# A change to a kernel

A Trainium2 kernel in raw Bass. Each change is traced through the code before it is run; then its result is given, and at the end why.

## The inputs

From the reference program:

~~~python
D_MODEL = 1024
BATCH = 1
SEQ = 256
DEPTH = 1
GRID_W = 64
CTX_LEN = 256
RMS_EPS = 1e-6
N_MOD = 6
NA_HEADS = 8
NA_HEAD_DIM = 64
NA_WIDTH = NA_HEADS * NA_HEAD_DIM
WIN_ROWS = 8
WIN_COLS = 16
NA_QCB = 16
NA_KCB = 32
HG_HEADS = 4
HG_DK = 128
HG_DV = 128
HG_KEY_WIDTH = HG_HEADS * HG_DK
HG_WIDTH = HG_HEADS * HG_DV
HG_CHUNK = 64
GQA_Q_HEADS = 8
GQA_KV_HEADS = 2
GQA_HEAD_DIM = 64
GQA_Q_WIDTH = GQA_Q_HEADS * GQA_HEAD_DIM
GQA_KV_WIDTH = GQA_KV_HEADS * GQA_HEAD_DIM
GQA_BLOCK = 128
ROPE_THETA = 10000.0
N_BRANCHES = 3
BRANCH_W = 512
N_GROUPS = 4
EXPERTS_PER_GROUP = 4
N_EXPERTS = N_GROUPS * EXPERTS_PER_GROUP
TOP_K = 2
EXPERT_HIDDEN = 512
IN_SPLITS = (NA_WIDTH, NA_WIDTH, NA_WIDTH,
             HG_KEY_WIDTH, HG_KEY_WIDTH, HG_KEY_WIDTH, HG_WIDTH, HG_WIDTH,
             GQA_Q_WIDTH, GQA_KV_WIDTH, GQA_KV_WIDTH,
             D_MODEL, D_MODEL, D_MODEL)
kernel_name = 'hybrid_na_hgrn2_gqa_hmoe_dit'
_drawn_inputs = setup_inputs
def setup_inputs(seed: int = 0) -> dict:
    key = jax.random.key(seed)
    ks = iter(jax.random.split(key, 32))
    d = D_MODEL
    def nrm(shape, s):
        return jax.random.normal(next(ks), shape, jnp.float32) * s
    return {
        'x': nrm((BATCH, SEQ, d), 1.0),
        'c': nrm((BATCH, d), 1.0),
        'ctx': nrm((BATCH, CTX_LEN, d), 1.0),
        'c_ctx': nrm((d,), 1.0),
        'w_ada': nrm((DEPTH, d, N_MOD * d), 0.5 * d ** -0.5),
        'b_ada': nrm((DEPTH, N_MOD * d), 0.02),
        'g_mix': 1.0 + nrm((DEPTH, d), 0.1),
        'g_ffn': 1.0 + nrm((DEPTH, d), 0.1),
        'w_in': nrm((DEPTH, d, IN_COLS), d ** -0.5),
        'na_rpb': nrm((DEPTH, NA_HEADS, 2 * WIN_ROWS - 1, 2 * WIN_COLS - 1), 0.1),
        'hg_lb_logits': nrm((DEPTH, 2, HG_KEY_WIDTH), 1.0),
        'hg_norm_g': 1.0 + nrm((DEPTH, HG_DV), 0.1),
        'gqa_qnorm_g': 1.0 + nrm((DEPTH, GQA_HEAD_DIM), 0.1),
        'gqa_knorm_g': 1.0 + nrm((DEPTH, GQA_HEAD_DIM), 0.1),
        'w_branch': nrm((DEPTH, N_BRANCHES, BRANCH_W, d), BRANCH_W ** -0.5),
        'w_out': nrm((DEPTH, d, d), d ** -0.5),
        'w_group_router': nrm((DEPTH, d, N_GROUPS), d ** -0.5),
        'b_group_router': nrm((DEPTH, N_GROUPS), 0.01),
        'w_expert_router': nrm((DEPTH, d, N_EXPERTS), d ** -0.5),
        'b_expert_router': nrm((DEPTH, N_EXPERTS), 0.01),
        'w_exp_gate': nrm((DEPTH, N_EXPERTS, d, EXPERT_HIDDEN), d ** -0.5),
        'w_exp_up': nrm((DEPTH, N_EXPERTS, d, EXPERT_HIDDEN), d ** -0.5),
        'w_exp_down': nrm((DEPTH, N_EXPERTS, EXPERT_HIDDEN, d), EXPERT_HIDDEN ** -0.5),
        'g_final': 1.0 + nrm((d,), 0.1),
    }
def setup_inputs(seed=0):
    import zlib
    import numpy as np
    out = dict(_drawn_inputs(seed))
    spreads = {}
    factors = {'b_ada': 3.642,
     'g_mix': 2.972,
     'na_rpb': 8.0,
     'hg_norm_g': 4.031,
     'gqa_qnorm_g': 8.0,
     'gqa_knorm_g': 8.0,
     'b_group_router': 53.874,
     'b_expert_router': 64.0,
     'g_ffn': 4.481}
    for name, (base, spread) in spreads.items():
        noise = np.random.default_rng([zlib.crc32(name.encode()), seed]).standard_normal(out[name].shape)
        drawn = base * np.exp(spread * noise) if base else spread * noise
        out[name] = jnp.asarray(drawn.astype(out[name].dtype))
    for name, factor in factors.items():
        out[name] = (out[name] * factor).astype(out[name].dtype)
    return out
~~~

## The kernel

This version passes the check below. Parts that the changes do not touch are left out, as marked.

~~~python
import numpy as np
import concourse.bass as bass
from concourse import mybir
from concourse.alu_op_type import AluOpType as ALU
from contextlib import ExitStack
F32 = mybir.dt.float32
I32 = mybir.dt.int32
I8 = mybir.dt.int8
ACT = mybir.ActivationFunctionType
AX = mybir.AxisListType
P = 128
D = 1024
KD = D // P
L = 256
NT = L // P
GRID = 64
ROWS = L // GRID
WR, WC = 8, 16
HD = 64
NH = 8
HGH = 4
NE = 16
# ... lines 23 to 27 left out
CAP = 64
PAIRS = NE // 2
MAXPASS = L // CAP
# ... lines 31 to 38 left out
FSLOTS = 3
SLOTS = 10
SLOT = 4096
# ... lines 42 to 46 left out
MIXES = 4
MIX_K = KD // MIXES
# ... lines 49 to 52 left out
def group_fills(name):
    if name in ("ff", "fb", "hi", "nk", "nv"):
        n = 4
    elif name[:2] in ("br",):
        n = 4
    else:
        n = 2
    return [(name, i, "dve" if name[:2] in ("br", "ou") else "act") for i in range(n)]
# ... lines 61 to 67 stand in the diff
PARTS = 4
PART_K = KD // PARTS
PARTS_AFTER = ("hq", "hg", "hi", "nk", "nq", "nv", "gq", "gkv")
def fill_no(name, i=0):
    return [f[:2] for f in FILLS].index((name, i))
# ... lines 73 to 77 left out
FILLER = [n for n in range(fill_no("gq"), fill_no("br0"))]
FILLER_AT = {i: [] for i in range(STEPS)}
for _i, _n in enumerate(FILLER):
    FILLER_AT[_i * STEPS // len(FILLER)].append(_n)
G_STEP = [i for i in range(STEPS) if fill_no("gkv", 1) in FILLER_AT[i]][0]
# ... lines 83 to 89 stand in the diff
for _i in range(STEPS):
    if _i == 2 * 4:
        SHARED += [("gqT", 0), ("gqT", 1), ("gkT", 0)]
    SHARED += [("ada", g) for g in ada_in_step(_i)]
    SHARED += [("pT", 2 * _i), ("pT", 2 * _i + 1)]
def shared_no(name, i=0):
    return SHARED.index((name, i))
def build(nc, d):
    ctx = ExitStack()
    with ctx:
        TOTAL = 55521
        sb = ctx.enter_context(nc.sbuf_tensor("sb", [P, TOTAL], F32))
        banks = [ctx.enter_context(nc.psum_tensor(f"bank{i}", [P, 512], F32)) for i in range(8)]
        proj = banks[0:3]
        shared = banks[3:5]
        score = banks[5:7]
        pv_bank = banks[7]
        route_bank = (banks[7], banks[6])
        def at(start, *dims):
            n = int(np.prod(dims))
            v = sb[:, start:start + n]
            if len(dims) == 2:
                v = v.rearrange("p (a b) -> p a b", b=dims[1])
            if len(dims) == 3:
                v = v.rearrange("p (a b c) -> p a b c", b=dims[1], c=dims[2])
            return v
        slot = [at(i * SLOT, SLOT) for i in range(9)]
        A0 = FSLOTS * SLOT
        na_k = at(A0, 4, 2 * L)
# ... lines 119 to 126 stand in the diff
        gkv = at(A0 + 11264, 4, 256)
        B0 = A0 + 3 * SLOT
        hT = at(B0, KD, 2 * L)
        F0 = B0 + 4096
        T_lat = at(F0, 8, L)
        forget = at(F0, 2, 8, L)
        ada_mix.append(at(F0, KD, 512))
        sq = at(F0 + SLOT, KD, 512)
        F_ctx = at(F0 + 2048, 8, L)
        Kc = at(F0 + 4096, 8, L)
        kcn = at(F0 + 6144, 8, L)
        gates = at(F0 + 2048, 3 * KD, L)
        o_sb, o_tmp = at(F0, 4, L), at(F0 + 1024, 4, L)
        b_rows = at(F0, 4, 512)
        C0 = F0 + 8192
        rstd_row = at(C0, 512)
        QR = at(C0 + 1024, 4, L)
        row5 = at(C0 + 1024, D)
# ... lines 145 to 151 stand in the diff
        k_rot = at(C0 + 6656, NT, 128)
        h_sb = at(C0, KD, P)
        g_last = at(C0 + 4096, D)
        he = at(C0 + 5120, EH)
        sl = at(C0 + 5632, EH)
        heT = at(C0 + 6656, KH, P)
        y_sb = at(C0 + 7168, D)
        S0 = at(C0 + 7168, 8, P)
        row2 = at(C0 + 7168, D)
        bT = at(C0 + 8192, 4, L)
        na_q = at(C0 + 9216, 4, L)
        aT = na_q
        slot.append(at(C0 + 8192, SLOT))
        gq = at(C0 + 10240, NT, 512)
        gqT = at(C0 + 11264, 4, L)
        cT = gqT
        gkT = at(C0 + 12288, 512)
        S_now = [at(C0 + 12288 + 256 * i, NT, P) for i in range(2)]
        normed, xg, sq_out = at(2 * SLOT, NT, D), at(2 * SLOT + 2048, NT, 512), (at(2 * SLOT + 3072, 1024), slot[8][:, 0:1024])
        y_back = at(SLOT, 2 * NT, D)
        E0 = C0 + 12800
# ... lines 173 to 184 left out
        cvec = keep(KD * 32, KD, 32)
# ... lines 186 to 189 left out
        warm = keep(1)
# ... lines 191 to 196 left out
        zeros = at(C0 + 512, 256)
        ones_now = at(C0 + 768, P)
# ... lines 199 to 213 left out
        xT = [[at(C0 + 6144, 4, P), at(C0 + 6656, 4, P)],
              [at(C0 + 12288, 4, P), sb[:, pos[0] - 2 * NT * P:pos[0]].rearrange("p (a b) -> p a b", b=P)]]
        ada_part = [xn[:, i, :] for i in range(2)]
        ada_sum = {g: at(F0 + 4096 + 512 * i, 512) for i, g in enumerate(ROW_GROUPS)}
        ada_sum.update({6: at(C0 + 11264, 512), 7: at(C0 + 11776, 512), 8: at(C0 + 12288, 512),
# ... lines 219 to 225 stand in the diff
        x_in = [sem(f"x_in{i}") for i in range(4)]
        mix_in, ff_in = [sem(f"mix_in{i}") for i in range(MIXES)], [sem(f"ff_in{i}") for i in range(4)]
        first_in = sem("first_small_in")
        mix_ready, mix_out = sem("mix_ready"), sem("mix_out")
        sq_by = {"act": sem("sq_by_act"), "dve": sem("sq_by_dve")}
        c_in, small_in, bias_in, masks_in, xnat_in, glast_in = [sem(n) for n in (
            "c_in", "small_in", "bias_in", "masks_in", "xnat_in", "glast_in")]
# ... lines 233 to 237 left out
        shared_ready, shared_out = sem("shared_ready"), sem("shared_out")
        rms_ready, rms_root, c_ready = sem("rms_ready"), sem("rms_root"), sem("c_ready")
        h_ready = sem("h_ready")
        ones_set = sem("ones_set")
# ... lines 242 to 248 stand in the diff
        scores_ready, max_ready, exp_ready = sem("scores_ready"), sem("max_ready"), sem("exp_ready")
        norm_ready, pv_ready, pv_out = sem("norm_ready"), sem("pv_ready"), sem("pv_out")
        sig_gates = sem("sig_gates")
        brow_in = sem("brow_in")
# ... lines 253 to 275 left out
        block = ctx.enter_context(nc.Block())
        def wait_emptied(eng, n):
            who, count_ = emptied(n)
            eng.wait_ge(out_by[who], count_)
        def ada_place(g):
# ... lines 281 to 286 stand in the diff
                sp.dma_start(slot[s], d["expert_w"][bass.ds(row, 1), :, :].rearrange("a p n -> p (a n)")
                             if not isinstance(row, int) else d["expert_w"][row, :, :]).then_inc(w_in_[s], 16)
            def load_half(s, row, h):
                cols = slice(2048 * h, 2048 * h + 2048)
                sp.dma_start(slot[s][:, cols], d["expert_w"][row, :, cols]).then_inc((w_in_, w_in_late)[h][s], 16)
# ... lines 292 to 308 left out
            for i in range(4):
                sp.dma_start(hT[:, 2 * i:2 * i + 2, :], d["xcT"][:, 2 * i:2 * i + 2, :]).then_inc(x_in[i], 16)
            for g in range(MIXES):
                sp.dma_start(ada_mix[g].rearrange("p a b -> p (a b)"), d["ada_mix"][g, :, :]).then_inc(mix_in[g], 16)
                cols = slice(1024 * g, 1024 * g + 1024)
                sp.dma_start(slot[0][:, cols], d["front_w"][0, :, cols]).then_inc(ff_in[g], 16)
                if g == 1:
                    sp.dma_start(small[:, SMALL_FIRST:SMALL], d["small_w"][:, SMALL_FIRST:SMALL]).then_inc(small_in, 16)
            sp.dma_start(masks[:, :, :], d["level_masks"]).then_inc(masks_in, 16)
            for n, name in enumerate(FRONT):
# ... lines 319 to 322 left out
                if name == "gate5":
# ... lines 324 to 326 left out
                    sp.wait_ge(shared_out, shared_no("ada", 11) + 1)
                    load_half(7, 2, 0)
                cols = SLOT // 2 if name == "gkv" else SLOT
                s = SLOT_OF[n]
                sp.dma_start(slot[s][:, 0:cols], d["front_w"][n, :, 0:cols]).then_inc(w_in_[s], 16)
# ... lines 332 to 342 left out
            sp.wait_ge(shared_out, shared_no("pT", 2 * STEPS - 1) + 1)
# ... lines 344 to 347 left out
            sp.wait_ge(shared_out, shared_no("ada", 11) + 1)
# ... lines 349 to 370 left out
            for i in (1, 0):
                for t in range(NT):
                    cols = slice(512 * i, 512 * i + 512)
                    sp.wait_ge(fin_by["act" if i == 0 else "dve"], t + 1)
                    sp.dma_start(d["out"][t * P:t * P + P, cols], normed[:, t, cols]).then_inc(stored, 16)
            sp.wait_ge(stored, 16 * 2 * NT)
        @block.gpsimd
        def _(pool):
# ... lines 379 to 390 left out
            pool.wait_ge(c_ready, 1)
            for q in range(PARTS * len(POOLED)):
                g, k0 = POOLED[q // PARTS], q % PARTS * PART_K
                pool.wait_ge(ada_in[q % 2], 16 * (q // 2 + 1))
                if q == 4 * PARTS:
                    pool.wait_ge(shared_out, shared_no("kc", 3) + 1)
# ... lines 397 to 415 left out
            for x, rot, c_, s_, nh in ((gq, g_rot, qcos, qsin, NH), (gkv, k_rot, kcos, ksin, 2)):
                for t in range(NT):
                    xv = x[:, t, 0:nh * HD].rearrange("p (h a f c) -> p h a f c", a=2, f=2, c=16)
                    rv = rot[:, t, :].rearrange("p (h a f c) -> p h a f c", a=2, f=2, c=16)
                    sv = s_[:, t, :].rearrange("p (a f c) -> p a f c", a=2, f=2)
                    for f in range(2):
                        ins = pool.tensor_tensor(rv[:, :, :, f, :], xv[:, :, :, 1 - f, :],
                                                 sv[:, :, f, :].unsqueeze(1).broadcast_to([P, nh, 2, 16]), ALU.mult)
                    link(ins)
                    xh = x[:, t, 0:nh * HD].rearrange("p (h c) -> p h c", c=HD)
                    link(pool.tensor_tensor(xh, xh, c_[:, t, :].unsqueeze(1).broadcast_to([P, nh, HD]), ALU.mult))
                    link(pool.tensor_tensor(x[:, t, 0:nh * HD], x[:, t, 0:nh * HD], rot[:, t, :], ALU.add))
            kx = gkv[:, NT:4, 0:128].rearrange("p t (h c) -> p t h c", c=HD)
            gk = sm("gkn").unsqueeze(1).unsqueeze(1).broadcast_to([P, 2, 2, HD])
# ... lines 430 to 434 left out
                pool.indirect_dma_start(y_back[:, q, :], None, d["y_rows"][:, :],
                                        bass.IndirectOffsetOnAxis(slot_rows[:, q:q + 1], 0)).then_inc(y_in[q], 16)
            pool.nop()
        @block.scalar
# ... lines 439 to 451 stand in the diff
            for g in range(MIXES):
                act.wait_ge(mix_ready, g + 1)
                if g > 1:
                    act.wait_ge(shared_ready, shared_no("mix", g - 2) + 1)
                act.activation(ada_rows[:, g % 2, :], score[g % 2][:, :], ACT.Copy).then_inc(mix_out, 1)
            act.wait_ge(lb_in, 1)
            act.activation(lb_e, lb_e, ACT.Exp).then_inc(lb_ready, 1)
            def fill(n):
                name, i, who = FILLS[n]
                assert who == "act"
                ps = banks[BANK_OF[n]]
                act.wait_ge(fill_ready, n + 1)
                two = ps[:, :].rearrange("p (a b) -> p a b", a=2)
                done = out_by["act"]
                if name in ("ff", "fb"):
                    act.activation(forget[:, :, 4 * (name == "fb") + i, :], two, ACT.Sigmoid).then_inc(done, 1)
                elif name in ("hq", "hg"):
                    raw, sig = (QR, sig_q) if name == "hq" else (bT, sig_g)
                    act.activation(raw[:, 2 * i:2 * i + 2, :], two, ACT.Copy)
                    act.activation(sig[:, 2 * i:2 * i + 2, :], two, ACT.Sigmoid).then_inc(done, 1)
                elif name == "hi":
                    act.activation(v_hg[:, i, :], ps[:, :], ACT.Copy).then_inc(done, 1)
                elif name == "nk":
                    act.activation(na_k[:, i, :], ps[:, :], ACT.Copy).then_inc(done, 1)
                elif name == "nq":
                    act.activation(na_q[:, 2 * i:2 * i + 2, :], two, ACT.Copy, scale=QSCALE).then_inc(done, 1)
                elif name == "nv":
                    if i == 0:
                        act.wait_ge(silu_hg, 2)
                    act.activation(na_v[:, i, :], ps[:, :], ACT.Copy).then_inc(done, 1)
                elif name == "gq":
                    act.activation(gq[:, i, :], ps[:, :], ACT.Copy).then_inc(done, 1)
                elif name == "gkv":
                    act.activation(gkv[:, 2 * i:2 * i + 2, :], two, ACT.Copy).then_inc(done, 1)
                elif name[:4] == "gate":
                    c = 4 * int(name[4:]) + 2 * i
# ... lines 488 to 494 stand in the diff
            fill(fill_no("nv", 3))
            for i in range(2):
                act.wait_ge(shared_ready, shared_no("osq", i) + 1)
                act.activation(o_tmp[:, 2 * i:2 * i + 2, :],
                               shared[shared_no("osq", i) % 2][:, :].rearrange("p (a b) -> p a b", a=2),
                               ACT.Sqrt, bias=sm("eps"), scale=1.0 / P).then_inc(shared_out, 1)
            for i in range(STEPS):
                for e in range(2):
                    act.wait_ge(max_ready, 2 * i + e + 1)
                    if i:
                        act.wait_ge(shared_ready, shared_no("pT", 2 * i - 2 + e) + 1)
                    act.activation(probs[:, e, :], score[e][:, :], ACT.Exp, bias=nmax[:, 2 * i + e:2 * i + e + 1],
                                   accum_out=sums[:, 2 * i + e:2 * i + e + 1]).then_inc(exp_ready, 1)
                for n in FILLER_AT[i]:
                    fill(n)
                if i == G_STEP:
                    act.wait_ge(g_sum, 1)
                    act.activation(g_ms, g_ms, ACT.Sqrt, bias=sm("eps"), scale=1.0 / HD).then_inc(g_root, 1)
# ... lines 513 to 517 left out
            for t in range(NT):
                for i in range(2):
                    u = 2 * t + i
                    cols = slice(512 * i, 512 * i + 512)
# ... lines 522 to 536 left out
            act.activation(xn[:, 1, :], x_nat[:, 1, :], ACT.Copy, scale=stat[:, 1:2]).then_inc(xn_ready, 1)
# ... lines 538 to 543 left out
            def pair(n):
                act.wait_ge(gate_ready, n + 1)
                act.wait_ge(he_ready, n)
                act.activation(sl, banks[2][:, :], ACT.Silu).then_inc(silu_ready, 1)
                act.wait_ge(turned, n + 1)
                act.wait_ge(down_ready, 2 * n)
                act.activation(heT, banks[6][:, :].rearrange("p (a b) -> p a b", b=P), ACT.Copy).then_inc(heT_ready, 1)
# ... lines 551 to 586 left out
        def _(pe):
# ... lines 588 to 591 left out
            def fill(n):
                name, i, _ = FILLS[n]
                ps = banks[BANK_OF[n]]
                before = [m for m in range(n) if BANK_OF[m] == BANK_OF[n]]
                if before:
                    wait_emptied(pe, before[-1])
                g = FRONT.index(name)
                w = slot[SLOT_OF[g]]
                if i == 0:
                    take_slot(g)
                if name in ("fb", "nk"):
                    for k in range(KD):
                        ins = pe.matmul(ps[:, :], lhs(w, k, i * P), hT[:, k, :], start=(k == 0), stop=(k == KD - 1))
                elif name in ("hq", "hg", "nq") or name[:4] == "gate":
                    for c in range(2):
                        for k in range(KD):
                            ins = pe.matmul(ps[:, c * L:(c + 1) * L], lhs(w, k, (2 * i + c) * P), hT[:, k, 0:L],
                                            start=(k == 0), stop=(k == KD - 1))
                elif name in ("hi", "nv", "gq"):
                    for k in range(KD):
                        ins = pe.matmul(ps[:, :], hT[:, k, i * P:(i + 1) * P], w[:, k * 512:(k + 1) * 512],
                                        start=(k == 0), stop=(k == KD - 1))
                elif name == "gkv":
                    for c in range(2):
                        for k in range(KD):
                            t = 2 * i + c
                            ins = pe.matmul(ps[:, c * 256:(c + 1) * 256], hT[:, k, t * P:(t + 1) * P],
                                            w[:, k * 256:(k + 1) * 256], start=(k == 0), stop=(k == KD - 1))
                elif name[:2] == "br":
                    b = int(name[2])
                    src = (aT, bT, cT)[b]
                    for c in range(2):
                        for k in range(4):
                            ins = pe.matmul(ps[:, c * L:(c + 1) * L], lhs(w, k, (2 * i + c) * P, D), src[:, k, :],
                                            start=(k == 0), stop=(k == 3))
                elif name[:3] == "out":
                    for k in range(KD):
                        if name == "out0" and i == 0 and k % 2 == 0:
                            pe.wait_ge(out_by["dve"], 8 + k // 2 + 1)
                        ins = pe.matmul(ps[:, :], yT[:, k, i * P:(i + 1) * P], w[:, k * 512:(k + 1) * 512],
                                        start=(k == 0), stop=(k == KD - 1))
                ins.then_inc(fill_ready, 1)
                if name not in [f[0] for f in FILLS[n + 1:]]:
                    pe.wait_ge(fill_ready, n + 1)
                    pe.sem_inc(w_used, 1)
            def take_shared(n):
                if n >= 2:
                    pe.wait_ge(shared_out, n - 1)
# ... lines 640 to 652 stand in the diff
                pe.wait_ge(xy_ready, LEVELS + 1)
                for dr in range(2):
                    ps = take_shared(shared_no("lev8", dr))
                    for h in range(HGH):
                        kk = (X if dr else Y)[:, dr * 4 + h, dr * P:(dr + 1) * P]
                        qq = (Y if dr else X)[:, dr * 4 + h, (1 - dr) * P:(2 - dr) * P]
                        ins = pe.matmul(ps[:, h * P:(h + 1) * P], kk, qq, start=True, stop=True)
                    ins.then_inc(shared_ready, 1)
            def ctx_keys(parts):
                pe.wait_ge(kc_ready, 1)
                for q in parts:
                    dr, t = q // 2, q % 2
                    ps = take_shared(shared_no("kc", q))
                    for h in range(HGH):
                        ins = pe.transpose(ps[:, h * P:(h + 1) * P], Kc[:, dr * 4 + h, t * P:(t + 1) * P], ident)
                    ins.then_inc(shared_ready, 1)
            def ctx_state():
                pe.wait_ge(shared_out, shared_no("kc", 3) + 1)
                wait_emptied(pe, fill_no("hi", 3))
                for dr in range(2):
                    ps = take_shared(shared_no("s0", dr))
                    for h in range(HGH):
                        for t in range(NT):
                            ins = pe.matmul(ps[:, h * P:(h + 1) * P], kc_tile(dr, t, h), v_hg[:, NT + t, h * P:(h + 1) * P],
                                            start=(t == 0), stop=(t == NT - 1))
                    ins.then_inc(shared_ready, 1)
            def kc_tile(dr, t, h):
                o = F0 + 6144 + ((dr * 2 + t) * HGH + h) * P
                return sb[:, o:o + P]
            def outputs():
                pe.wait_ge(xy_ready, LEVELS + 2)
                pe.wait_ge(shared_out, shared_no("lev8", 1) + 1)
                for i in range(2):
                    ps = take_shared(shared_no("o", i))
                    for hh in range(2):
# ... lines 688 to 698 stand in the diff
            def square_sums():
                pe.wait_ge(o_sq, 1)
                for i in range(2):
                    ps = take_shared(shared_no("osq", i))
                    pe.matmul(ps[:, :], ones, o_tmp[:, 2 * i:2 * i + 2, :].rearrange("p a b -> p (a b)"),
                              start=True, stop=True).then_inc(shared_ready, 1)
            def turn_gqa():
                pe.wait_ge(gqa_ready, 1)
                for i in range(2):
                    ps = take_shared(shared_no("gqT", i))
                    for r in range(2):
                        for t in range(NT):
                            src = gq[:, t, (2 * i + r) * P:(2 * i + r + 1) * P]
                            ins = pe.transpose(ps[:, r * L + t * P:r * L + (t + 1) * P], src, ident)
                    ins.then_inc(shared_ready, 1)
                ps = take_shared(shared_no("gkT"))
# ... lines 715 to 717 left out
            def ada_turn(g):
                pe.wait_ge(ada_summed, POOLED.index(g) + 1)
                ps = take_shared(shared_no("ada", g))
# ... lines 721 to 743 left out
            def values(i):
                kind, t, c = UNITS[i]
                pe.wait_ge(shared_out, shared_no("pT", 2 * i + 1) + 1)
# ... lines 747 to 755 left out
            def mix(g):
# ... lines 757 to 759 left out
                for k in range(KD):
                    q = 32 * (k % 4)
                    ins = pe.matmul(score[g % 2][q:q + 32, :], cvec[:, k, :], ada_mix[g][:, k, :],
                                    start=(k < 4), stop=(k >= KD - 4))
                ins.then_inc(mix_ready, 1)
            def mix_turn(g):
                pe.wait_ge(mix_out, g + 1)
                ps = take_shared(shared_no("mix", g))
                for c in range(4):
# ... lines 769 to 793 stand in the diff
                    ins = pe.matmul(banks[BANK_OF[i]][:, :], lhs(slot[0], k, i * P), hT[:, k, :],
                                    start=(k == 0), stop=(k == KD - 1))
                    if k == KD - 1:
                        ins.then_inc(fill_ready, 1)
# ... lines 798 to 800 left out
            for n in range(4, fill_no("hg", 1)):
                fill(n)
            ctx_keys((0, 1))
            fill(fill_no("hg", 1))
            ctx_keys((2, 3))
            for v in range(4):
                level(v)
                fill(fill_no("hi", v))
            for v in range(4, 8):
                level(v)
                fill(fill_no("nk", v - 4))
            ctx_state()
            fill(fill_no("nq", 0))
            across()
            fill(fill_no("nq", 1))
# ... lines 816 to 820 left out
            wait_emptied(pe, fill_no("nv", 3))
            for i in range(STEPS):
                if i == 2 * 4:
                    turn_gqa()
                    pe.wait_ge(shared_out, shared_no("gkT") + 1)
# ... lines 826 to 846 left out
            def keep_warm(n):
                for _ in range(n):
                    pe.matmul(score[0][:, 0:256], ident, small[:, 0:256], start=True, stop=True)
            def turn_tokens(t, h):
                pe.wait_ge(x1_ready, 2 * t + h + 1)
                if t == 0 and h == 0:
                    pe.wait_ge(shared_out, len(SHARED))
# ... lines 854 to 926 left out
            def gate(n, pair_, m=None):
                pe.wait_ge(silu_ready, n)
                two_experts(banks[2], pair_, KD, h_sb, m=m, n=n).then_inc(gate_ready, 1)
            def up(n, pair_, m=None):
                pe.wait_ge(he_ready, n)
                two_experts(banks[3], pair_, KD, h_sb, m=m).then_inc(up_ready, 1)
# ... lines 933 to 938 left out
            def down(n, pair_, halves=range(2)):
# ... lines 940 to 942 left out
                for i in halves:
                    two_experts(banks[4 + i], pair_, KH, heT, 2048 * i).then_inc(down_ready, 1)
# ... lines 945 to 990 left out
        def _(dve):
            steps = [0]
            def link(ins):
                steps[0] += 1
                ins.then_inc(v_step, 1)
                dve.wait_ge(v_step, steps[0])
# ... lines 997 to 1004 stand in the diff
            dve.wait_ge(rms_root, 1)
            link(dve.reciprocal(rstd_row, rstd_row))
            def add_ada(g):
                n = shared_no("ada", g)
                ps = shared_wait(n)
                if g in ROW_GROUPS:
# ... lines 1011 to 1013 left out
                    dst = (row2, row5)[r // 2][:, 512 * (r % 2):512 * (r % 2) + 512]
                    dve.tensor_tensor(dst, ps[:, :], b_rows[:, r, :], ALU.add).then_inc(shared_out, 1)
                else:
                    parts, dst = ps[:, :].rearrange("p (c q) -> p c q", c=4), mod[:, 4 * g:4 * g + 4, 0]
                    dve.tensor_reduce(dst, parts, AX.X, ALU.add).then_inc(shared_out, 1)
            b_ada = sm("b_ada")
            dve.wait_ge(first_in, 16)
            for g in range(MIXES):
                ks = slice(MIX_K * g, MIX_K * g + MIX_K)
                for k in range(KD)[ks]:
                    dve.tensor_tensor(hT[:, k, :], hT[:, k, :], rstd_row, ALU.mult)
                parts = shared_wait(shared_no("mix", g))[:, :].rearrange("p (c q s) -> p c s q", c=4, q=4)[:, :, 0:2, :]
                dve.tensor_reduce(mod[:, ks, :], parts[:, 0:2], AX.X, ALU.add)
                link(dve.tensor_reduce(mod[:, KD + MIX_K * g:KD + MIX_K * g + MIX_K, :], parts[:, 2:4], AX.X, ALU.add))
                dve.sem_inc(shared_out, 1)
# ... lines 1029 to 1047 left out
            for dr in range(2):
                name = ("ff", "fb")[dr]
                for h in range(HGH):
                    j = dr * 4 + h
                    dve.wait_ge(out_by["act"], emptied(fill_no(name, h))[1])
# ... lines 1053 to 1055 left out
                keys = (X if dr else Y)[:, dr * 4:dr * 4 + 4, :]
                link(dve.tensor_scalar(keys, T_lat[:, dr * 4:dr * 4 + 4, :], -1.0, 1.0, ALU.mult, ALU.add))
                dve.tensor_scalar(Kc[:, dr * 4:dr * 4 + 4, :], F_ctx[:, dr * 4:dr * 4 + 4, :], -1.0, 1.0,
                                  ALU.mult, ALU.add)
                for h in range(HGH):
                    j = dr * 4 + h
                    dst = kcn[:, j, :]
                    if dr == 0:
                        dve.memset(dst[:, L - 1:L], 1.0)
                        ins = dve.tensor_tensor_scan(dst[:, 0:L - 1][:, ::-1], F_ctx[:, j, 1:L][:, ::-1],
                                                     zeros[:, 0:L - 1], 1.0, ALU.mult, ALU.add)
                    else:
                        dve.memset(dst[:, 0:1], 1.0)
                        ins = dve.tensor_tensor_scan(dst[:, 1:L], F_ctx[:, j, 0:L - 1],
                                                     zeros[:, 0:L - 1], 1.0, ALU.mult, ALU.add)
# ... lines 1071 to 1076 stand in the diff
            dve.tensor_tensor(X[:, 0:4, :], QR, T_lat[:, 0:4, :], ALU.mult)
            dve.tensor_tensor(Y[:, 4:8, :], QR, T_lat[:, 4:8, :], ALU.mult).then_inc(xy_ready, 2)
            def shared_copy(n, dst):
                dve.tensor_copy(dst, shared_wait(n)[:, :]).then_inc(shared_out, 1)
            for q in range(4):
                o = F0 + 6144 + q * 512
                shared_copy(shared_no("kc", q), sb[:, o:o + 512])
# ... lines 1084 to 1107 stand in the diff
                dve.tensor_tensor(xv[:, :, 1, :], xv[:, :, 1, :], left, ALU.mult)
                ins = dve.tensor_tensor(yv[:, :, 0, :], yv[:, :, 0, :], right, ALU.mult)
                if v < LEVELS:
                    ins.then_inc(xy_ready, 1)
                    dve.tensor_tensor(T_of[v], pairs[:, :, 0], pairs[:, :, 1], ALU.mult).then_inc(v_step, 1)
                    steps[0] += 1
                else:
                    ins.then_inc(xy_ready, 1)
            T_of = [at(F0, 2048)]
            for v in range(1, LEVELS):
                size = 2048 >> v
                T_of.append(at(C0 if v % 2 else F0, size))
            T_of.append(at(C0, 2048 >> LEVELS))
            dve.wait_ge(masks_in, 16)
            products(0)
            for v in range(1, LEVELS):
                products(v)
                dve.wait_ge(v_step, steps[0])
                dve.wait_ge(xy_ready, v + 1)
                join(v)
# ... lines 1128 to 1134 stand in the diff
            for q in range(2):
                shared_copy(shared_no("o", q), o_sb[:, 2 * q:2 * q + 2, :].rearrange("p a b -> p (a b)"))
            def o_reciprocal(i):
                dve.wait_ge(shared_out, shared_no("osq", i) + 1)
                half = o_tmp[:, 2 * i:2 * i + 2, :]
# ... lines 1140 to 1149 left out
            def gqa_squares():
                wait_emptied(dve, fill_no("gkv", 1))
# ... lines 1152 to 1155 left out
                dve.tensor_reduce(g_ms, g_sq.rearrange("p (a b) -> p a b", b=HD), AX.X, ALU.add).then_inc(g_sum, 1)
# ... lines 1157 to 1160 left out
            def maxima(i):
# ... lines 1162 to 1164 left out
                for e in range(2):
# ... lines 1166 to 1172 left out
                    dve.tensor_reduce(nmax[:, u:u + 1], s[:, :], AX.X, ALU.max, negate=True).then_inc(max_ready, 1)
# ... lines 1174 to 1179 left out
            def values_out(k):
                dve.wait_ge(pv_ready, 4 * (k + 1))
                dst = (aT if k < 2 else cT)[:, :, (k % 2) * P:(k % 2 + 1) * P]
                dve.tensor_copy(dst, pv_bank[:, :].rearrange("p (c q) -> p c q", c=4)).then_inc(pv_out, 1)
# ... lines 1184 to 1205 left out
            dve.wait_ge(shared_out, shared_no("ada", 11) + 1)
# ... lines 1207 to 1233 left out
            def residual(n):
                i, t = int(FILLS[n][0][3]), FILLS[n][1]
                cols = slice(512 * i, 512 * i + 512)
                dve.wait_ge(fill_ready, n + 1)
                dve.tensor_tensor(xn[:, t, cols], banks[BANK_OF[n]][:, :], row2[:, cols], ALU.mult).then_inc(dve_out, 1)
                dve.wait_ge(dve_out, emptied(n)[1])
                dve.tensor_tensor(x_nat[:, t, cols], x_nat[:, t, cols], xn[:, t, cols], ALU.add).then_inc(x1_ready, 1)
# ... lines 1241 to 1343 left out
            def gated(n):
# ... lines 1345 to 1347 left out
                dve.tensor_tensor(he, sl, banks[3][:, :], ALU.mult).then_inc(he_ready, 1)
            def turned_out(n):
                dve.wait_ge(turn_ready, n - (LAST - 1))
                dve.tensor_copy(ST_now, banks[7][:, 0:NT * P].rearrange("p (t c) -> p t c", t=NT)).then_inc(cutT_ready, 1)
# ... lines 1352 to 1361 left out
            def experts_out(n):
                if isinstance(n, int):
                    dve.wait_ge(y_stored, 16 * n)
                for i in range(2):
                    dve.wait_ge(down_ready, 2 * n + (i + 1))
                    cols = slice(512 * i, 512 * i + 512)
                    dve.tensor_tensor(y_sb[:, cols], banks[4 + i][:, :], row5[:, cols], ALU.mult).then_inc(y_out, 1)
# ... lines 1369 to 1443 left out
def shape_constants():
    f = np.float32
    i = np.arange(P)
    rank = np.arange(NE, 0, -1, dtype=f)
    t = np.arange(L)
    pos = np.stack([t // GRID, t % GRID], axis=-1).astype(f)
    n_freq = HD // 4
    inv = np.power(f(10000.0), -np.arange(n_freq, dtype=f) / f(n_freq)).astype(f)
    ang = (pos[:, :, None] * inv).astype(f)
    cos = np.concatenate([np.cos(ang)] * 2, axis=-1).reshape(NT, P, HD).transpose(1, 0, 2)
    sin = np.concatenate([-np.sin(ang), np.sin(ang)], axis=-1).reshape(NT, P, HD).transpose(1, 0, 2)
    return {
        "ident": np.eye(P, dtype=f), "ones": np.ones((P, P), f),
        "upto": (i[:, None] <= i[None, :]).astype(f),
        "iota": np.tile(np.arange(1, CAP + 1, dtype=f), (P, 1)),
        "eps": np.full((P, 1), EPS, f),
        "limits": np.tile(np.arange(1, MAXPASS, dtype=f) * CAP, (P, 1)),
        "rank": np.tile(rank, (P, 1)), "first_slot": np.tile(np.arange(NE, dtype=f) * CAP - 1, (P, 1)), "cos": cos.astype(f), "sin": sin.astype(f),
# ... lines 1462 to 1474 stand in the diff
    c0 = np.clip(col - WC // 2, 0, GRID - WC)
    inside = (col[None, :] >= c0[:, None]) & (col[None, :] < c0[:, None] + WC)
    dc = np.where(inside, col[None, :] - col[:, None] + WC - 1, 0)
    out = np.full((P, NH, RB, GRID), NEG, np.float32)
    for half in range(2):
        for i in range(RB):
            dr = i - 2 - half + WR - 1
            rows = rpb[:, dr][:, dc]
            out[half * GRID:(half + 1) * GRID, :, i, :] = np.where(inside[:, None, :], rows.transpose(1, 0, 2), np.float32(NEG))
# ... lines 1484 to 1490 left out
def kernel(**inputs):
    import concourse.bacc as bacc
    from concourse.bass_utils import run_bass_kernel_spmd
    a = {k: np.asarray(v) for k, v in inputs.items()}
    x, ctx_ = a["x"][0], a["ctx"][0]
# ... lines 1496 to 1533 left out
    small.update({
        "b_ada": columns(a["b_ada"][0]), "g_mix": columns(a["g_mix"][0]), "g_ffn": columns(a["g_ffn"][0]),
        "lb": columns(a["hg_lb_logits"][0].reshape(-1)), "hg_g": columns(a["hg_norm_g"][0]),
        "gqn": np.tile(a["gqa_qnorm_g"][0], (P, 1)), "gqn_swapped": np.tile(swapped(a["gqa_qnorm_g"][0]), (P, 1)),
        "gkn": np.tile(a["gqa_knorm_g"][0], (P, 1)), "gkn_swapped": np.tile(swapped(a["gqa_knorm_g"][0]), (P, 1)),
        "router_b": np.tile(np.concatenate([a["b_group_router"][0], a["b_expert_router"][0]]), (P, 1)),
# ... lines 1540 to 1542 left out
    arrays = {
# ... lines 1544 to 1547 left out
        "b_rows": np.tile(a["b_ada"][0].reshape(12, 512)[list(ROW_GROUPS)], (P, 1, 1)),
# ... lines 1549 to 1552 left out
        "g_last": np.tile(a["g_final"], (P, 1)),
# ... lines 1554 to 1562 left out
~~~

## The check

Each version is built for the chip and then run in the instruction-level simulator with its race detector on. The run must end, and the outputs must be finite and agree with the reference within bounds. A version can fail by a data race, a semaphore race, a deadlock, NaN or inf, wrong values, a read of memory that it has not written, or a refusal by the build. The simulator fills memory that was never written with NaN and refuses most reads of bytes that still belong to an earlier tile.

## Change 1, to the kernel above

~~~diff
--- before.py
+++ after.py
@@ -61,7 +61,7 @@
 FILLS = [f for g in FRONT if g[:3] != "out" for f in group_fills(g)]
 FILLS += [(f"out{i}", t, "dve") for t in range(NT) for i in range(2)]
 PBANKS = 3
-WARM = 14
+WARM = (12, 4, 1, 3)
 BANK_OF = [7 if f[:2] == ("ff", 3) else n % PBANKS for n, f in enumerate(FILLS)]
 ROW_GROUPS = (4, 5, 10, 11)
 POOLED = (6, 7, 8, 9, 4, 5, 10, 11)
@@ -83,7 +83,7 @@
 GATE_FILLS = fill_no("gate5", 1)
 LEVELS = 8
 SHARED = [("mix", g) for g in range(MIXES)] + [("kc", i) for i in range(4)]
-SHARED += [(f"lev{v}", i) for v in range(LEVELS) for i in range(4)] + [("s0", i) for i in range(2)]
+SHARED += [(f"lev{v}", i) for v in range(LEVELS) for i in range(NT)] + [("s0", i) for i in range(2)]
 SHARED += [("lev8", i) for i in range(2)] + [("o", i) for i in range(2)] + [("osq", i) for i in range(2)]
 def ada_in_step(i):
     return [POOLED[i]] if 0 <= i < len(POOLED) else []
@@ -119,8 +119,9 @@
         na_v = at(A0 + 2048, 4, 512)
         sig_q, sig_g = at(A0 + 2048, 4, L), at(A0 + 3072, 4, L)
         na_bias = at(A0 + 4096, NH, RB * GRID)
-        X = at(A0 + 7168, 8, L)
-        Y = at(A0 + 9216, 8, L)
+        Y = at(A0 + 7168, 8, L)
+        X = at(A0 + 9216, 8, L)
+        HALF = HGH * L
         probs = at(A0 + 7168, 2, 512)
         probsT = at(A0 + 8192, 2, 512)
         ada_mix = [at(o, KD, 512) for o in (A0, A0 + SLOT, A0 + 2 * SLOT)]
@@ -145,7 +146,9 @@
         v_hg = at(C0 + 2048, 4, 512)
         x_nat = at(C0 + 2048, NT, D)
         ada_rows = at(C0 + 2048, 2, 512)
-        AT = at(C0 + 4096, 6, 512)
+        AT = at(C0 + 4096, 4, 512)
+        k_both = at(C0 + 6144, HGH, L)
+        k_level = at(A0 + 11264, HGH, L)
         yT = at(C0 + 4096, KD, L)
         g_sq = at(C0 + 4096, 1536)
         g_rot = at(C0 + 5632, NT, 512)
@@ -219,7 +222,7 @@
                         9: sb[:, pos[0] - 2 * NT * P:pos[0]]})
         fin_part, fin_bias = keep(4), keep(2)
         slot_rows = ctx.enter_context(nc.sbuf_tensor("slot_rows", [P, 2 * NT], I32))
-        masks = ctx.enter_context(nc.sbuf_tensor("masks", [P, 2 * (LEVELS - 1), P], I8))
+        masks = ctx.enter_context(nc.sbuf_tensor("masks", [P, LEVELS - 1, P], I8))
         passes = ctx.enter_context(nc.sbuf_tensor("passes", [1, 1], I32))
         def sem(name):
             return ctx.enter_context(nc.semaphore(name))
@@ -242,7 +245,7 @@
         lb_in, lb_ready = sem("lb_in"), sem("lb_ready")
         silu_hg = sem("silu_hg")
         kc_ready = sem("kc_ready")
-        xy_ready = sem("xy_ready")
+        xy_ready, k_level_ready = sem("xy_ready"), sem("k_level_ready")
         o_sq, o_rec, b_ready = sem("o_sq"), sem("o_rec"), sem("b_ready")
         g_sum, g_root, g_rec, gqa_ready = sem("g_sum"), sem("g_root"), sem("g_rec"), sem("gqa_ready")
         g_tab = sem("g_tab")
@@ -281,6 +284,10 @@
             return ada_sum[g]
         def slot_value(s):
             return 16 * USES[s] if s < FSLOTS else 0
+        def two_halves(start, apart, m, n):
+            v = sb[:, start:start + 2 * (m + apart)].rearrange("p (s x) -> p s x", s=2)
+            v = v[:, :, 0:n].rearrange("p s (b two m) -> p s b two m", two=2, m=m)
+            return v[:, :, :, 0, :].rearrange("p s b m -> p b s m")
         @block.sync
         def _(sp):
             def load(s, row):
@@ -439,13 +446,12 @@
         def _(act):
             act.dma_start(cvec, d["cvec"]).then_inc(c_in, 16)
             act.dma_start(small[:, 0:SMALL_FIRST], d["small_w"][:, 0:SMALL_FIRST]).then_inc(first_in, 16)
-            act.wait_ge(c_in, 16)
-            act.activation(cvec, cvec, ACT.Silu).then_inc(c_ready, 1)
-            act.wait_ge(ones_set, 1)
-            act.activation(warm, ones_now[:, 0:1], ACT.Sqrt)
             for k in range(0, KD, 2):
                 act.wait_ge(x_in[k // 2], 16)
                 act.activation(sq[:, k, :], hT[:, k, :], ACT.Square).then_inc(sq_by["act"], 1)
+            act.wait_ge(c_in, 16)
+            act.activation(cvec, cvec, ACT.Silu).then_inc(c_ready, 1)
+            act.activation(warm, ones_now[:, 0:1], ACT.Sqrt)
             act.wait_ge(rms_ready, 1)
             act.wait_ge(first_in, 16)
             act.activation(rstd_row, pv_bank[:, :], ACT.Sqrt, bias=sm("eps"), scale=1.0 / D).then_inc(rms_root, 1)
@@ -488,7 +494,19 @@
                     if c == 0:
                         act.wait_ge(shared_out, shared_no("s0", 1) + 1)
                     act.activation(gates[:, c:c + 2, :], two, ACT.Copy).then_inc(done, 1)
-            for n in range(fill_no("nv", 2) + 1):
+            def level_keys(v):
+                m = 1 << (v - 1)
+                act.wait_ge(xy_ready, v + 1)
+                dst = k_level.rearrange("p h l -> p (h l)").rearrange("p (b s m) -> p b s m", s=2, m=m)
+                act.activation(dst, two_halves(A0 + 7168, 3 * HALF, m, HALF), ACT.Copy).then_inc(k_level_ready, 1)
+            for n in range(fill_no("hi")):
+                fill(n)
+            level_keys(1)
+            for v in range(LEVELS):
+                if 0 < v < LEVELS - 1:
+                    level_keys(v + 1)
+                fill(fill_no("hi", v) if v < 4 else fill_no("nk", v - 4))
+            for n in range(fill_no("nq"), fill_no("nv", 2) + 1):
                 fill(n)
             act.wait_ge(shared_out, shared_no("o", 1) + 1)
             act.activation(o_tmp, o_sb, ACT.Square).then_inc(o_sq, 1)
@@ -640,13 +658,16 @@
                 return shared[n % 2]
             def level(v):
                 pe.wait_ge(xy_ready, v + 1)
-                for q in range(4):
-                    dr, t = q // 2, q % 2
-                    ps = take_shared(shared_no(f"lev{v}", q))
+                pe.wait_ge(k_level_ready, v)
+                for t in range(NT):
+                    ps = take_shared(shared_no(f"lev{v}", t))
                     for h in range(HGH):
-                        j = dr * 4 + h
-                        kk = (X if dr else Y)[:, j, t * P:(t + 1) * P]
-                        qq = (QR[:, h] if v == 0 else (Y if dr else X)[:, j])[:, t * P:(t + 1) * P]
+                        o = h * L + t * P
+                        if v == 0:
+                            kk, qq = k_both[:, h, t * P:(t + 1) * P], QR[:, h, t * P:(t + 1) * P]
+                        else:
+                            kk = k_level[:, h, t * P:(t + 1) * P]
+                            qq = two_halves(A0 + 7168 + HALF + o, HALF, 1 << (v - 1), P)
                         ins = pe.matmul(ps[:, h * P:(h + 1) * P], kk, qq, start=True, stop=True)
                     ins.then_inc(shared_ready, 1)
             def across():
@@ -688,11 +709,10 @@
                         h = 2 * i + hh
                         for t in range(NT):
                             o = ps[:, hh * L + t * P:hh * L + (t + 1) * P]
+                            cols = slice(h * P, (h + 1) * P)
+                            pe.matmul(o, v_hg[:, t, cols], AT[:, t, cols], start=True, stop=False)
+                            pe.matmul(o, v_hg[:, 1 - t, cols], AT[:, NT + 1 - t, cols], start=False, stop=False)
                             for dr in range(2):
-                                cols = slice(h * P, (h + 1) * P)
-                                pe.matmul(o, v_hg[:, t, cols], AT[:, dr * 3 + t, cols], start=(dr == 0), stop=False)
-                                if t != dr:
-                                    pe.matmul(o, v_hg[:, dr, cols], AT[:, dr * 3 + 2, cols], start=False, stop=False)
                                 qq = (Y if dr else X)[:, dr * 4 + h, t * P:(t + 1) * P]
                                 ins = pe.matmul(o, S0[:, dr * 4 + h, :], qq, start=False, stop=(dr == 1))
                     ins.then_inc(shared_ready, 1)
@@ -769,25 +789,30 @@
                     ins = pe.transpose(ps[:, c * P:(c + 1) * P], ada_rows[:, g % 2, c * P:(c + 1) * P], ident)
                 ins.then_inc(shared_ready, 1)
             pe.wait_ge(ones_set, 1)
-            for _ in range(WARM):
-                pe.matmul(score[1][:, 0:P], ones_now, ones_now, start=True, stop=True)
+            def keep_warm(n):
+                for _ in range(n):
+                    pe.matmul(banks[2][:, 0:256], ones_now, zeros, start=True, stop=True)
+            keep_warm(WARM[0])
             for k in range(KD):
                 pe.wait_ge(sq_by["dve" if k % 2 else "act"], k // 2 + 1)
                 ins = pe.matmul(pv_bank[:, :], ones_now, sq[:, k, :], start=(k == 0), stop=(k == KD - 1))
             ins.then_inc(rms_ready, 1)
+            keep_warm(WARM[1])
             pe.wait_ge(c_ready, 1)
             pe.wait_ge(first_in, 16)
             mix(0)
+            keep_warm(WARM[2])
             mix_turn(0)
+            keep_warm(WARM[3])
             for k in range(KD):
                 g = k // MIX_K
                 pe.wait_ge(h_ready, k + 1)
                 if k % 2 == 0:
                     pe.wait_ge(ff_in[k // 2], 16)
                 for i in range(4):
-                    if (k % MIX_K, i) == (0, 2) and g + 1 < MIXES:
+                    if (k % MIX_K, i) == (0, 1) and g + 1 < MIXES:
                         mix(g + 1)
-                    if (k % MIX_K, i) == (1, 1) and g + 1 < MIXES:
+                    if (k % MIX_K, i) == (1, 0) and g + 1 < MIXES:
                         mix_turn(g + 1)
                     if k == 0 and i == 3:
                         pe.wait_ge(rms_root, 1)
@@ -997,8 +1022,8 @@
             def shared_wait(n):
                 dve.wait_ge(shared_ready, n + 1)
                 return shared[n % 2]
+            dve.memset(zeros, 0.0)
             dve.memset(ones_now, 1.0).then_inc(ones_set, 1)
-            dve.memset(zeros, 0.0)
             for k in range(1, KD, 2):
                 dve.wait_ge(x_in[k // 2], 16)
                 dve.tensor_tensor(sq[:, k, :], hT[:, k, :], hT[:, k, :], ALU.mult).then_inc(sq_by["dve"], 1)
@@ -1071,6 +1096,7 @@
                 link(ins)
             link(dve.tensor_tensor(Kc, Kc, kcn, ALU.mult))
             dve.sem_inc(kc_ready, 1)
+            dve.tensor_tensor(k_both, Y[:, 0:4, :], X[:, 4:8, :], ALU.add)
             dve.wait_ge(out_by["act"], emptied(fill_no("hq", 1))[1])
             dve.tensor_tensor(QR, QR, sig_q, ALU.mult).then_inc(silu_hg, 1)
             dve.wait_ge(silu_hg, 1)
@@ -1084,24 +1110,23 @@
             dve.wait_ge(out_by["act"], emptied(fill_no("hg", 1))[1])
             dve.tensor_tensor(bT, bT, sig_g, ALU.mult).then_inc(silu_hg, 1)
             def products(v):
-                for q in range(4):
-                    dr, t = q // 2, q % 2
-                    n = shared_no(f"lev{v}", q)
+                for t in range(NT):
+                    n = shared_no(f"lev{v}", t)
                     ps = shared_wait(n)[:, :].rearrange("p (h t) -> p h t", h=HGH)
-                    dst = AT[:, dr * 3 + t, :].rearrange("p (h t) -> p h t", h=HGH)
+                    dst = AT[:, t, :].rearrange("p (h t) -> p h t", h=HGH)
                     if v == 0:
                         m = ident.unsqueeze(1).broadcast_to([P, HGH, P])
                         dve.tensor_tensor(dst, ps, m, ALU.mult).then_inc(shared_out, 1)
                     else:
-                        m = masks[:, dr * (LEVELS - 1) + v - 1, :].unsqueeze(1).broadcast_to([P, HGH, P])
-                        dve.wait_ge(shared_out, n - 3)
+                        m = masks[:, v - 1, :].unsqueeze(1).broadcast_to([P, HGH, P])
+                        dve.wait_ge(shared_out, n - 1)
                         dve.copy_predicated(dst, m, ps).then_inc(shared_out, 1)
             def join(v):
                 m = 1 << (v - 1)
                 t_ = T_of[v - 1]
                 pairs = t_.rearrange("p (b s) -> p b s", s=2)
-                xv = at(A0 + 7168, 2048).rearrange("p (b s m) -> p b s m", s=2, m=m)
-                yv = at(A0 + 9216, 2048).rearrange("p (b s m) -> p b s m", s=2, m=m)
+                xv = at(A0 + 9216, 2048).rearrange("p (b s m) -> p b s m", s=2, m=m)
+                yv = at(A0 + 7168, 2048).rearrange("p (b s m) -> p b s m", s=2, m=m)
                 nb = 2048 // (2 * m)
                 left = pairs[:, :, 0:1].broadcast_to([P, nb, m])
                 right = pairs[:, :, 1:2].broadcast_to([P, nb, m])
@@ -1128,7 +1153,7 @@
             for q in range(2):
                 shared_copy(shared_no("s0", q), S0[:, 4 * q:4 * q + 4, :].rearrange("p a b -> p (a b)"))
             for dr in range(2):
-                shared_copy(shared_no("lev8", dr), AT[:, dr * 3 + 2, :])
+                shared_copy(shared_no("lev8", dr), AT[:, NT + dr, :])
             dve.wait_ge(v_step, steps[0])
             dve.wait_ge(xy_ready, LEVELS + 1)
             join(LEVELS)
@@ -1462,13 +1487,12 @@
     }
 def level_masks():
     i = np.arange(P)
-    out = np.zeros((P, 2 * (LEVELS - 1), P), np.int8)
+    out = np.zeros((P, LEVELS - 1, P), np.int8)
     for v in range(LEVELS - 1):
         m = 1 << v
         same = (i[:, None] // (2 * m)) == (i[None, :] // (2 * m))
         right = (i // m) % 2 == 1
-        out[:, v, :] = same & ~right[:, None] & right[None, :]
-        out[:, LEVELS - 1 + v, :] = same & right[:, None] & ~right[None, :]
+        out[:, v, :] = same & (right[:, None] != right[None, :])
     return out
 def bias_layout(rpb):
     col = np.arange(GRID)
~~~

### Trace

1. The diff, in order.
 - `WARM` becomes a tuple of four counts.
 - `SHARED` has `NT`=2 entries per level instead of 4.
 - Y and X swap places: Y at A0+7168, X at A0+9216. `HALF`=1024 is added.
 - `AT` shrinks to 4×512 (C0+4096..6144). `k_both` goes at C0+6144..7168 and `k_level` at A0+11264..12288.
 - `masks` halves to 7, and semaphore `k_level_ready` is added.
 - `two_halves` builds a strided view.
 - ScalarE: the Silu on `cvec` and the `warm` Sqrt move behind the squares, and the line `act.wait_ge(ones_set, 1)` goes.
 - ScalarE: `level_keys` is added and the fill loop is split.
 - TensorE: `level`, `outputs`, `keep_warm` on `banks[2]`, and the positions of mix.
 - VectorE: memset order, `k_both`, `products`, `join` bases, the lev8 copy. `level_masks` is halved.

2. Shared numbering. mix takes 0..3, kc 4..7, lev0 8..9, lev1 10..11, lev7 22..23, s0 24..25. The levels drop from 32 entries to 16, so later parity on `shared[n % 2]` is kept. In `products(v)`, n's target `AT[:, t]` was last written at n-2, and `dve.wait_ge(shared_out, n - 1)` covers that count. `take_shared(n)` waits n-1 and so covers n-2 in the same bank. This closes.

3. Does `two_halves` pick the right halves? For the keys, start is A0+7168, apart 3072: s=0 begins at Y[0:4] (dr 0 keys), s=1 at A0+10240+m, the right halves of X[4:8] (dr 1 keys). For v=1, m=1, b=512; for v=4, m=8, b=64; for v=7, m=64, b=8. For the queries, start is A0+8192+o, apart 1024: s=0 is Y[4:8] left halves (dr 1), s=1 is X[0:4] right halves (dr 0), with n=128 and b=64, 8, 1. A left key meets a right query in dr 0 and a right key a left query in dr 1. The mask `same & (right[:, None] != right[None, :])` keeps just those. The operand has three free dims with steps 2m, apart+m and 1, all within the 16-bit step; dim 0 alone carries partitions. Values agree.

4. Level 0 and outputs. `k_both` is Y[0:4]+X[4:8], both key sets, times QR under `ident`: the sum of both diagonals. It is written before `join` changes X or Y, and its inputs were linked. The write precedes the xy_ready increment of 2 in VectorE's stream, and `level(0)` waits for that. In `outputs`, for t=0 the cross term uses v_hg tile 1 and AT[:, 3], which is lev8 dr 1 (keys tile 1, queries tile 0); for t=1 it uses v_hg tile 0 and AT[:, 2], which is dr 0. Only the first matmul has start, only the dr 1 state term has stop. Values agree.

5. Can the level chain deadlock, or `k_level` be overwritten early? ScalarE fills through hg, then `level_keys(1)` waits xy_ready>=2, which VectorE gives at once as 2. TensorE's level(1) waits k_level_ready>=1. `level_keys(2)` waits xy_ready>=3, from `join(1)`, which follows `products(1)`, which needs shared_ready of both lev1 tiles; level(1) does not need hi1 evacuated. A middle trip, v=4: `level_keys(5)` waits 6, from join(4). Last, v=6: `level_keys(7)` waits 8, from join(6). Seven increments meet level(7)'s wait of 7. The same chain orders the overwrite of `k_level` after level(v)'s matmuls, and join(v) after ScalarE's reads. No cycle, no overlap.

6. Space and earlier tenants. `k_level` ends at A0+12288=B0, clear of hT. The third `ada_mix` place covers A0+8192..12288, read by mix(2); ScalarE's `mix_ready` waits precede. `gkv` writes there only after a later fill_ready from TensorE, whose matmuls complete in order. `k_both` takes the bytes old AT rows 4 and 5 had. Closed on the printed lines.

7. `keep_warm` writes `banks[2][:, 0:256]` from `ones_now` and `zeros`. TensorE waits ones_set, and the memset of zeros now comes before the memset that increments it. Fill ff2 later starts its own group with start at k=0. The second `def keep_warm` binds later, after the first calls. Closed.

8. What replaced the removed ScalarE wait? The remaining sequence is: DMA starts for cvec and small, `act.wait_ge(x_in[k // 2], 16)` for four DMAs, Squares with increments to sq_by, `act.wait_ge(c_in, 16)`, Silu, then `act.activation(warm, ones_now[:, 0:1], ACT.Sqrt)`. The input `ones_now` at C0+768 is written by VectorE: `dve.memset(ones_now, 1.0).then_inc(ones_set, 1)`. Is there another path from that memset to this read? x_in is incremented by SP's loads of `d["xcT"]`, c_in by ScalarE's own load; neither is a VectorE signal. The first waits that could carry VectorE's progress are `rms_ready` and its successors, and `act.wait_ge(rms_ready, 1)` stands after the warm activation. Program order on ScalarE says nothing about VectorE: the Trainium skill's architecture page states that the engines run in parallel and synchronize only through semaphores.

9. Could SP carry the order? The lines before SP's xcT loads are left out; no printed line makes SP wait on ones_set, and these are the first input loads. The memset is likely long finished in time, so the value would be right, but the ordering is a matter of semaphores, not of time. The question stays open as a race.

10. Weighing. The level rewrite, numbering, masks and buffers hold. The fault is the read of `ones_now` by ScalarE's `warm` activation, unordered against VectorE's memset since `act.wait_ge(ones_set, 1)` went; it is present on every schedule, and early. The forecast is that the race detector reports a data race on `ones_now`.

Verdict before the run: it fails with a data race (chance of passing: 10 in 100).

### Result

The version failed with a data race.

~~~text
RaceCondition: Single-core race (core 0)
READ(sb) without proper synchronization with prior op WRITE(sb) which is DVE instruction #2, but this READ is only synchronized with DVE instructions through #0.
Prior Instruction I-3504 : DVE Memset out=[dt.float32@sb_set+37632:[[55521, 128], [1, 128]]] mode=Const constant=1065353216  update:S[ones_set]++1
Current Instruction I-691 : ACT Activation out=[dt.float32@sb_set+51417:[[55521, 128], [1, 1]]] in=[dt.float32@sb_set+37632:[[55521, 128], [1, 1]], 0, 1, 0] func=ActivationFunctionType.Sqrt 
~~~

## Why change 1 failed

Another version passed the same check. Against the failing version:

~~~diff
--- before.py
+++ after.py
@@ -451,6 +451,7 @@
                 act.activation(sq[:, k, :], hT[:, k, :], ACT.Square).then_inc(sq_by["act"], 1)
             act.wait_ge(c_in, 16)
             act.activation(cvec, cvec, ACT.Silu).then_inc(c_ready, 1)
+            act.wait_ge(ones_set, 1)
             act.activation(warm, ones_now[:, 0:1], ACT.Sqrt)
             act.wait_ge(rms_ready, 1)
             act.wait_ge(first_in, 16)
@@ -789,21 +790,21 @@
                     ins = pe.transpose(ps[:, c * P:(c + 1) * P], ada_rows[:, g % 2, c * P:(c + 1) * P], ident)
                 ins.then_inc(shared_ready, 1)
             pe.wait_ge(ones_set, 1)
-            def keep_warm(n):
+            def warm_up(n):
                 for _ in range(n):
                     pe.matmul(banks[2][:, 0:256], ones_now, zeros, start=True, stop=True)
-            keep_warm(WARM[0])
+            warm_up(WARM[0])
             for k in range(KD):
                 pe.wait_ge(sq_by["dve" if k % 2 else "act"], k // 2 + 1)
                 ins = pe.matmul(pv_bank[:, :], ones_now, sq[:, k, :], start=(k == 0), stop=(k == KD - 1))
             ins.then_inc(rms_ready, 1)
-            keep_warm(WARM[1])
+            warm_up(WARM[1])
             pe.wait_ge(c_ready, 1)
             pe.wait_ge(first_in, 16)
             mix(0)
-            keep_warm(WARM[2])
+            warm_up(WARM[2])
             mix_turn(0)
-            keep_warm(WARM[3])
+            warm_up(WARM[3])
             for k in range(KD):
                 g = k // MIX_K
                 pe.wait_ge(h_ready, k + 1)
~~~

The message names the pair. VectorE's `dve.memset(ones_now, 1.0).then_inc(ones_set, 1)` writes `sb_set+37632`, and ScalarE's `act.activation(warm, ones_now[:, 0:1], ACT.Sqrt)` reads that address. The address recounts: C0 is 36864, and `ones_now` is at C0+768, which is 37632.

In the kernel before the change, `act.wait_ge(ones_set, 1)` stood directly in front of the activation. The change moved the Silu and the activation behind the squares and dropped that wait. The waits left in front are `x_in`, raised by SP's loads, and `c_in`, raised by ScalarE's own load. Neither carries VectorE's progress, so the read is "only synchronized with DVE instructions through #0". `act.wait_ge(rms_ready, 1)`, which would carry it through TensorE's wait on `ones_set`, comes after the activation.

The deciding rule is the Trainium skill's architecture page: engines run in parallel and synchronize only through semaphores.

The added `act.wait_ge(ones_set, 1)` removes the race and is a real cure, because it orders the read after the memset. On a chip a read before the memset would take old bytes, but only into `warm`, and no printed line reads `warm`. With lines left out, harm to an output is not settled, and it is not run.

The trace in hindsight. Step 8 decided it: it listed the remaining ScalarE waits and found none that follows VectorE's memset.

Step 9 rested on left-out lines of SP and guessed "these are the first input loads"; its open question is settled by "only synchronized with DVE instructions through #0". The passing version keeps the level rewrite, `k_both`, `k_level` and the masks, so the doubts closed in steps 2 to 7 raised no failure in the simulator's check. The trace named no second fault.

To carry over. When an instruction is moved on its engine and a wait beside it is dropped, list the waits that still precede it and check that one of them follows the other engine's write of each operand, even for a throwaway table-warming activation.
